# A change to a kernel

A Trainium2 kernel in raw Bass. Each change is traced through the code before it is run; then its result is given, and at the end why.

## The inputs

From the reference program:

~~~python
D_MODEL = 1024
BATCH = 1
SEQ = 256
DEPTH = 1
CHUNK = 64
D_SSM = D_MODEL // 2
SSM_GROUP = 16
N_GROUPS = D_SSM // SSM_GROUP
STATE = 64
N_HEADS = 8
HEAD_DIM = 64
D_ATTN = N_HEADS * HEAD_DIM
D_IN = D_SSM + 3 * D_ATTN
D_FF = 4 * D_MODEL
Q_BLOCK = 128
EPS = 1e-6
DT_MIN = 1e-3
DT_MAX = 1e-1
DEPTH_2 = 2
MLA_HEADS = 8
MLA_NOPE = 64
MLA_ROPE = 32
MLA_V = 64
MLA_Q_RANK = 256
MLA_KV_RANK = 128
NSA_HEADS = 8
NSA_KV_HEADS = 2
NSA_HPG = NSA_HEADS // NSA_KV_HEADS
NSA_HD = 64
NSA_ROT = NSA_HD // 4
L_CMP = 32
S_CMP = 16
CMP_HIDDEN = 128
L_SLC = 64
N_SEL = 16
WINDOW = 512
ROPE_THETA = 500000.0
D_FF_2 = 2816
ALPHA = (2 * DEPTH_2) ** 0.25
BETA = (8 * DEPTH_2) ** -0.25
LN_EPS = 1e-5
RMS_EPS = 1e-6
NEG = -1e30
BIG = 1e30
SPLITS = (MLA_Q_RANK, MLA_KV_RANK, MLA_ROPE, NSA_HEADS * NSA_HD, 6 * NSA_KV_HEADS * NSA_HD, 3 * NSA_HEADS, D_MODEL, D_MODEL)
D_IN_2 = sum(SPLITS)
_drawn_inputs = setup_inputs
def setup_inputs(seed=0):
    out = dict(first_inputs(seed))
    for name, value in second_inputs(seed + 1).items():
        if name != "x":
            out[name + "_2"] = value
    return out
def setup_inputs(seed=0):
    import zlib
    import numpy as np
    out = dict(_drawn_inputs(seed))
    spreads = {}
    factors = {'norm_mix': 5.144,
     'A_re': 64.0,
     'A_im': 3.159,
     'log_dt': 3.368,
     'B_re': 4.492,
     'B_im': 4.495,
     'C_re': 4.512,
     'C_im': 4.514,
     'b_glu': 8.0,
     'b_gate': 8.0,
     'norm_mlp': 3.25,
     'norm_final': 2.691,
     'q_norm_g_2': 8.0,
     'kv_norm_g_2': 8.0,
     'cmp_pe_k_2': 8.0,
     'cmp_k_w1_2': 3.432,
     'cmp_k_b1_2': 37.444,
     'cmp_k_w2_2': 3.366,
     'cmp_pe_v_2': 6.732,
     'cmp_v_b1_2': 8.0}
    for name, (base, spread) in spreads.items():
        noise = np.random.default_rng([zlib.crc32(name.encode()), seed]).standard_normal(out[name].shape)
        drawn = base * np.exp(spread * noise) if base else spread * noise
        out[name] = __import__('jax').numpy.asarray(drawn.astype(out[name].dtype))
    for name, factor in factors.items():
        out[name] = (out[name] * factor).astype(out[name].dtype)
    return out
~~~

## The kernel

This version passes the check below. Parts that the changes do not touch are left out, as marked.

~~~python
from contextlib import ExitStack
import numpy as np
import concourse.bass as bass
from concourse import mybir
F32 = mybir.dt.float32
F32R = mybir.dt.float32r
BF16 = mybir.dt.bfloat16
ALU = mybir.AluOpType
ACT = mybir.ActivationFunctionType
AX = mybir.AxisListType
P = 128
T = 256
NTT = T // P
D = 1024
KD = D // P
# ... lines 16 to 19 left out
STATES = 64
NG = 32
ST = NG * STATES // P
# ... lines 23 to 25 left out
SLAB = 2048
WCOLS = SLAB // KD
# ... lines 28 to 53 left out
for _name, _rows in (("norm_mix", 8), ("norm_mlp", 8), ("norm_final", 8), ("D_skip", 4), ("b_glu", 4),
# ... lines 55 to 57 left out
ROWS1 = _n
# ... lines 59 to 61 left out
                     ("ln_f2_b", 8), ("q_norm_g", 2), ("kv_norm_g", 1), ("cmp_k_b1", 1), ("cmp_v_b1", 1),
                     ("cmp_pe_k", 16), ("cmp_pe_v", 16)):
    ROW2[_name] = _n
    _n += _rows
# ... lines 66 to 72 stand in the diff
        ang = np.arange(T, dtype=np.float32)[:, None] * inv[None, :].astype(np.float32)
        cos, sin = np.cos(ang).astype(np.float32), np.sin(ang).astype(np.float32)
        c, s = np.ones((rows, T), np.float32), np.zeros((rows, T), np.float32)
        perm = np.zeros((rows, rows), np.float32)
        half = rot // 2
# ... lines 78 to 91 left out
def plan():
    slabs, used, last = [], [0, 0, 0, 0], [1, 2]
    def oldest():
        return 3 - sum(last)
    def add(what, part, slot=None):
# ... lines 97 to 162 left out
def hybrid_ssm_attention_kernel(nc, a, out):
    slabs, where = plan()
    for n, (_, _, slot, _u) in enumerate(slabs):
# ... lines 166 to 168 left out
    loads_so_far, total = [], [0, 0, 0, 0]
    for what, part, slot, _u in slabs:
        total[slot] += num_loads(what, part)
        loads_so_far.append(total[slot])
    with ExitStack() as ctx:
        def sb(name, shape, dt=F32):
            return ctx.enter_context(nc.sbuf_tensor(name, shape, dt))
        def sem(name):
            return ctx.enter_context(nc.semaphore(name))
        banks = ctx.enter_context(nc.psum_tensor("bank", [P, 8, 512], F32))
        bank = [banks[:, i, :] for i in range(8)]
        raw = sb("raw", [P, 4, SLAB])
        wh = sb("wh", [P, 4, SLAB], F32R)
        wl = sb("wl", [P, 4, SLAB], F32R)
        res = sb("res", [P, KD, T])
        tmp = sb("tmp", [P, KD, T])
        sq = sb("sq", [P, KD, T])
        u_parts = sb("u_parts", [P, KD, 2, T], F32R)
        uh, ul = u_parts[:, :, 0, :], u_parts[:, :, 1, :]
# ... lines 188 to 203 left out
        vec1 = sb("vec1", [P, ROWS1])
        vec2 = sb("vec2", [P, LAYERS, ROWS2])
        cmp_w2 = sb("cmp_w2", [P, LAYERS, 2, 2, HD])
        ident = sb("ident", [P, P])
        identb = sb("identb", [P, P], BF16)
        causal = sb("causal", [P, P], BF16)
        earlier = sb("earlier", [P, P], BF16)
# ... lines 211 to 226 left out
        raw_full = [sem(f"raw_full{i}") for i in range(4)]
        rounded = [sem(f"rounded{i}") for i in range(4)]
        split = [sem(f"split{i}") for i in range(4)]
        used = [sem(f"used{i}") for i in range(4)]
        dve_chain, act_chain, pool_chain = sem("dve_chain"), sem("act_chain"), sem("pool_chain")
        dve_n, act_n, pool_n = [0], [0], [0]
# ... lines 233 to 238 left out
        tr_ready = sem("tr_ready")
# ... lines 240 to 245 left out
        norm_out = sem("norm_out")
        norm_v = sem("norm_v")
        small_h, small_out = sem("small_h"), sem("small_out")
        tok_half = sem("tok_half")
        tok_stats = sem("tok_stats")
        tok_root = sem("tok_root")
        tok_scale = sem("tok_scale")
# ... lines 253 to 258 stand in the diff
        bank_zero = sem("bank_zero")
        seeded = sem("seeded")
        ffn_act = sem("ffn_act")
        gate_half, gate_sum = sem("gate_half"), sem("gate_sum")
# ... lines 263 to 270 left out
        def chain(eng, count, s, ins):
            count[0] += 1
            ins.then_inc(s, 1)
            eng.wait_ge(s, count[0])
        def slab_view(buf, slot, kt, c):
            return buf[:, slot, 0:kt * c].rearrange("p (k c) -> p k c", c=c)
# ... lines 277 to 280 left out
        def slab_loads(what, part, slot):
            def one(w_cols, kt, c):
                return [(slab_view(raw, slot, kt, c), w_cols)]
# ... lines 284 to 336 left out
        def sp_slab(sp, n, part=None, more=0):
            what, p0, slot, u = slabs[n]
            part = p0 if part is None else part
            if not (isinstance(more, int) and u + more == 0):
                sp.wait_ge(split[slot], more + u)
            for dst, src in slab_loads(what, part, slot):
                sp.dma_start(dst, src).then_inc(raw_full[slot], 16)
# ... lines 344 to 366 left out
        def act_round(act, n, more=0):
            what, part, slot, u = slabs[n]
            act.wait_ge(raw_full[slot], more * 16 + 16 * loads_so_far[n])
            if not (isinstance(more, int) and u + more == 0):
                act.wait_ge(used[slot], more + u)
            for src, dst in zip(slab_pieces(raw, n, False), slab_pieces(wh, n, True)):
                ins = act.copy(dst, src)
            ins.then_inc(rounded[slot], 1)
        def dve_split(dve, n, more=0):
            what, part, slot, u = slabs[n]
            dve.wait_ge(rounded[slot], more + u + 1)
            for src, upper, dst in zip(slab_pieces(raw, n, False), slab_pieces(wh, n, True), slab_pieces(wl, n, True)):
                ins = dve.tensor_tensor(dst, src, upper.bitcast(F32), ALU.subtract)
            ins.then_inc(split[slot], 1)
        def act_round_half(act, n, j):
            _w, _p, slot, u = slabs[n]
            if j == 0:
                act.wait_ge(raw_full[slot], 16 * loads_so_far[n])
                act.wait_ge(used[slot], u)
            c = slice(j * SLAB // 2, (j + 1) * SLAB // 2)
            ins = act.copy(wh[:, slot, c], raw[:, slot, c])
            if j == 1:
                ins.then_inc(rounded[slot], 1)
        def dve_split_quarter(dve, n, j):
            _w, _p, slot, u = slabs[n]
            if j == 0:
                dve.wait_ge(rounded[slot], u + 1)
# ... lines 394 to 396 left out
            if j == 3:
                ins.then_inc(split[slot], 1)
        def pe_slab(pe, n, more=0):
            slot, u = slabs[n][2:]
            pe.wait_ge(split[slot], more + u + 1)
            return slot
        def mm3(pe, o, wa, wb, xa, xb, start, stop, swap=False):
            for n, (w, x) in enumerate(((wa, xa), (wa, xb), (wb, xa))):
                if swap:
                    w, x = x, w
                mm = pe.matmul(o, w, x, start=start and n == 0, stop=stop and n == 2, skip_group_check=True)
            return mm
        zeros_t = zero_w[:, :].rearrange("p (a c) -> p a c", a=1).to_broadcast([P, T // P, P])
        def zero_bank(pe, b):
            for c in range(2):
                mm = pe.matmul(bank[b][:, c * T:(c + 1) * T], zero_w[:, :], zeros_t, start=c == 0, stop=True,
                               skip_group_check=True)
# ... lines 414 to 420 left out
        def rows_pe(pe, slot, b0, xh, xl, k0, j):
# ... lines 422 to 425 left out
            mm.then_inc(used[slot], 1)
        def rows_two(pe, b0, j, wait_a, wait_b):
# ... lines 428 to 435 left out
            mm.then_inc(used[slot_a], 1)
# ... lines 437 to 439 left out
            rows_part(pe, slot_b, b0, *b, 1, 1).then_inc(used[slot_b], 1)
        def ffn_pe(pe, n0, iters, has_up, ih0, j):
            per = 3 if has_up else 2
            net = net_index(j)
            def up_half(n, more, b, by_tile=False, turn=None):
# ... lines 445 to 460 left out
                mm.then_inc(used[slot], 1)
# ... lines 462 to 553 left out
        def seed(act, j, b0, scale, tt):
            if b0 == 4:
                act.wait_ge(bank_zero, (j - 1) // 3 + 1)
            else:
                act.wait_ge(norm_out, parts_count(j - 1, 1, 1))
# ... lines 559 to 563 left out
        def ffn_act_engine(act, n0, iters, has_up, ih0, j, scale):
            net = net_index(j)
            def epilogue(what, n, i, more, between=None):
# ... lines 567 to 569 left out
                if what == "up" and isinstance(i, int) and i == iters - 1:
                    act.wait_ge(tile_done, net + 1)
                    act.copy(up_z[:, 0, :], bank[6][:, T:2 * T]).then_inc(tile_half, 1)
                    act.wait_ge(used[slot], more + u + 1)
                    act.copy(up_z[:, 1, :], bank[7][:, T:2 * T]).then_inc(up_half_out, 1)
                    return
                if not has_up and isinstance(i, int) and i == iters - 1:
                    act.wait_ge(hid_ready, i + ih0)
                    act.wait_ge(tile_done, net + 1)
                    act.copy(gate_z[:, 0, :], bank[4][:, T:2 * T]).then_inc(tile_half, 1)
                    between()
                    act.wait_ge(used[slot], more + u + 1)
                    act.copy(gate_z[:, 1, :], bank[5][:, T:2 * T]).then_inc(gate_half, 1)
                    return
                act.wait_ge(used[slot], more + u + 1)
                if what == "up":
                    act.copy(up_z, halves(6)[1]).then_inc(up_half_out, 1)
# ... lines 587 to 590 left out
                act.copy(gate_z, halves(b)[1]).then_inc(gate_half, 1)
# ... lines 592 to 598 left out
            def round_product(b):
                act.wait_ge(hid_turned, net + 1)
                act.copy(hh[:, :, :], two(bank[b])).then_inc(hid_step, 1)
# ... lines 602 to 623 left out
        def ffn_dve_engine(dve, n0, iters, has_up, ih0, j):
            net = net_index(j)
            def epilogue(what, n, i, more, between=None):
# ... lines 627 to 668 left out
                if has_up and isinstance(i, int) and i == iters - 1:
# ... lines 670 to 683 left out
                    dve.tensor_tensor(lastl[:, 1, :], hid[:, 1, :], lasth[:, 1, :].bitcast(F32), ALU.subtract).then_inc(hid_ready, 1)
# ... lines 685 to 691 left out
                else:
                    if what == "down":
                        slot, u = slabs[n][2:]
                        dve.wait_ge(used[slot], more + u + 1)
# ... lines 696 to 703 left out
                dve.tensor_tensor(xl, hid[:, :, :], xh.bitcast(F32), ALU.subtract).then_inc(hid_ready, 1)
            def lower_product(b):
                dve.wait_ge(hid_step, 2 * ih0 + 2)
                dve.tensor_tensor(hl[:, :, :], two(bank[b]), hh[:, :, :].bitcast(F32), ALU.subtract).then_inc(hid_ready, 1)
# ... lines 708 to 730 left out
        y_tok = sq[:, :, :].rearrange("p k t -> p (k t)").rearrange("p (a d) -> p a d", a=NTT)
        gain_t, bias_t = (tmp[:, :, :].rearrange("p k t -> p (k t)")[:, i * D:(i + 1) * D] for i in range(2))
        def feats(x, half):
            return x[:, half * 512:(half + 1) * 512].rearrange("p (a c) -> p a c", a=2)
        def z_sums(j, tt, half):
            return bank[Z_BANK[j] + 2 * tt + half]
# ... lines 737 to 744 stand in the diff
        START_BANKS = (6, 2)
        LAST_SLAB = [None, where["out1"] + 3, where["ffn1"] + 2 * SLABS1 - 1]
        for l in range(LAYERS):
            LAST_SLAB += [where[("fa", l)] + 3 * SLABS2 - 1, where[("out2", l)] + 3, where[("fb", l)] + 3 * SLABS2 - 1]
        def out_count(j, tt, half):
# ... lines 750 to 752 left out
        def turn_half(pe, j, tt):
            y = y_tok if j == 1 else res_tok
            for half in range(2):
                pe.wait_ge(tok_out, out_count(j, tt, half))
                for k in range(4 * half, 4 * half + 4):
                    mm = pe.matmul(bank[2 * tt + half][:, (k % 4) * P:(k % 4 + 1) * P], y[:, tt, k * P:(k + 1) * P],
                                   ident[:, :], is_transpose=True, start=k % 4 == 0, stop=True, skip_group_check=True)
                mm.then_inc(turned, 1)
        def big_act(act, j, next_round, eps):
            def round_half(tt):
                c = slice(tt * P, (tt + 1) * P)
                for half in range(2):
                    act.wait_ge(turned, 2 + out_count(j, tt, half))
                    act.copy(uh[:, 4 * half:4 * half + 4, c],
                             bank[2 * tt + half].rearrange("p (k t) -> p k t", k=4)).then_inc(norm_h, 1)
            act.activation(affine[:, 0, 1:2], quarter[:, 1:2], ACT.Sqrt)
            for tt in range(NTT):
# ... lines 770 to 774 left out
                if j == 1:
                    for half in range(2):
                        act.wait_ge(tok_out, out_count(j, tt, half))
                        act.copy(res_tok[:, tt, half * 512:(half + 1) * 512], z_sums(j, tt, half)).then_inc(res_copy_act, 1)
# ... lines 779 to 796 left out
        def big_out(dve, j, rms, tt):
# ... lines 798 to 800 left out
            for half in range(2):
# ... lines 802 to 808 left out
                if rms:
                    ins = dve.scalar_tensor_tensor(out=(y_tok if j == 1 else res_tok)[:, tt, c], in0=z_sums(j, tt, half),
                                                   scalar=affine[:, tt, 0:1], in1=gain_t[:, c], op0=ALU.mult, op1=ALU.mult)
                else:
                    ins = dve.scalar_tensor_tensor(out=res_tok[:, tt, c], in0=y_tok[:, tt, c], scalar=affine[:, tt, 0:1],
                                                   in1=bias_t[:, c], op0=ALU.mult, op1=ALU.add)
                ins.then_inc(tok_out, 1)
        def big_lower(dve, j, tt):
            c = slice(tt * P, (tt + 1) * P)
            for half in range(2):
                k = slice(4 * half, 4 * half + 4)
                dve.wait_ge(norm_h, out_count(j, tt, half))
                dve.tensor_tensor(ul[:, k, c], bank[2 * tt + half].rearrange("p (k t) -> p k t", k=4),
                                  uh[:, k, c].bitcast(F32), ALU.subtract).then_inc(norm_out, 1)
        def big_dve(dve, j, rms, next_split):
# ... lines 824 to 828 left out
                if tt == 0:
                    half_stats(dve, j, 1, 0)
                big_lower(dve, j, tt)
            dve_split(dve, next_split)
# ... lines 833 to 841 stand in the diff
                src = a[g] if j == 2 else a[g][0]
                sp.dma_start(gain_t, src.rearrange("(o d) -> o d", o=1).to_broadcast([P, D])).then_inc(gain_in, 16)
                return
# ... lines 845 to 854 left out
        def keep_clock(pe, n, b):
            for _ in range(n):
                pe.matmul(bank[b][:, 0:T], zero_w[:, :], zeros_t, start=True, stop=True, skip_group_check=True)
# ... lines 858 to 863 left out
        def norm_act(act, idx, tb, kt, scale, y, o_h, meanwhile=None):
# ... lines 865 to 868 left out
            for k in range(kt):
                act.wait_ge(scaled, tb + k + 1)
                act.copy(o_h(k), y(k)).then_inc(small_h, 1)
        def norm_dve(dve, idx, tb, kt, gain, y, o_h, o_l):
            dve.wait_ge(root_done, idx + 1)
            chain(dve, dve_n, dve_chain, dve.reciprocal(rstd[:, :], rstd[:, :]))
            for k in range(kt + 2):
# ... lines 876 to 878 left out
                if k >= 2:
                    dve.wait_ge(small_h, tb + k - 1)
                    dve.tensor_tensor(o_l(k - 2), y(k - 2), o_h(k - 2).bitcast(F32), ALU.subtract).then_inc(small_out, 1)
# ... lines 882 to 887 left out
        def v1(name):
            return lambda k: vec1[:, ROW1[name] + k:ROW1[name] + k + 1]
# ... lines 890 to 904 left out
        col = lambda i: cols1[:, i, :]
        (DT, ADT, TURNS, WHOLE, FRAC, DECAY, AFRAC, SIN1, COS1, ARE, AIM, INV, FRE, FIM, CT) = range(15)
# ... lines 907 to 927 left out
        def wait_used(eng, n):
            slot, c = used_by(n)
            eng.wait_ge(used[slot], c)
        def lin_pe(pe, n, b, ready=None, kt=KD, c=WCOLS, tiles=2, xa=tile_u, xb=tile_l, inc=True):
            slot = pe_slab(pe, n)
            order = [(f, k) for f in range(tiles) for k in range(kt)]
            if ready is not None:
                order.sort(key=lambda x: x[1])
            for f, k in order:
                if ready is not None and f == 0:
                    ready(k)
                mm = mm3(pe, bank[b + f // 2][:, (f % 2) * T:(f % 2 + 1) * T],
                         slab_view(wh, slot, kt, c)[:, k, f * P:(f + 1) * P],
                         slab_view(wl, slot, kt, c)[:, k, f * P:(f + 1) * P],
                         xa(k), xb(k), k == 0 and (f % 2 == 0 or ready is None), k == kt - 1)
            if inc:
                mm.then_inc(used[slot], 1)
            return mm
        def first_tokens(pe, n, b, j=None):
            slot = pe_slab(pe, n)
            w, v = slab_view(wh, slot, KD, WCOLS), slab_view(wl, slot, KD, WCOLS)
            for tt in range(NTT):
# ... lines 950 to 952 left out
                for k in range(KD):
                    if k % 4 == 0 and j is not None:
                        pe.wait_ge(norm_out, parts_count(j, tt, k // 4))
                    mm = mm3(pe, bank[b][:, tt * WCOLS:(tt + 1) * WCOLS], uh[:, k, c], ul[:, k, c], w[:, k, :], v[:, k, :],
                             k == 0, k == KD - 1)
            mm.then_inc(used[slot], 1)
        def pair_tokens(pe, n, b, j):
# ... lines 960 to 962 left out
            for tt in range(NTT):
                c = slice(tt * P, (tt + 1) * P)
                for k in range(KD):
                    if tt == 0 and k == 6:
                        turn_half(pe, j, 1)
                    if k % 4 == 0:
                        pe.wait_ge(norm_out, parts_count(j, tt, k // 4))
                    if tt + 1 < NTT or k + 1 < KD:
                        mm3(pe, two(bank[b + tt]), uh[:, k, c], ul[:, k, c], both(wh, k), both(wl, k), k == 0, k == KD - 1)
                for x, w in ((uh, wl), (ul, wh), (uh, wh)) if tt == NTT - 1 else ():
                    for i, s in enumerate((slot, LEAD)):
                        mm = pe.matmul(two(bank[b + tt])[:, i, :], x[:, KD - 1, c], w[:, s, (KD - 1) * WCOLS:KD * WCOLS],
                                       start=False, stop=True, skip_group_check=True)
                        if x is uh and w is wh:
                            mm.then_inc(used[s], 1)
        def lin_quarter(pe, n, b, j):
# ... lines 979 to 985 left out
            if j == 3:
                mm.then_inc(used[slot], 1)
# ... lines 988 to 1017 left out
        def b1_sp(sp):
            for tt in range(NTT):
                sp.dma_start(res_tok[:, tt, :], a["x"][0].rearrange("(a p) d -> p a d", p=P)[:, tt, :]).then_inc(x_in[tt], 16)
            for n in range(N_FFN1):
                if n == 1:
                    start_vectors(sp, list(ROW1)[5:])
                    sp.dma_start(small[0:ST, 0:2], a["log_dt"][0].rearrange("(s g) -> s g", g=2)).then_inc(vec_in, 16)
                if n == 3:
                    steps_and_c(sp)
                    b_load(sp, 0)
                if n == 4:
                    b_load(sp, 1)
                if n in (6, 7, 8):
# ... lines 1031 to 1036 stand in the diff
            sp.wait_ge(glu_l, 2)
            sp.wait_ge(av_done, HEADS)
            gain_loads(sp, BIG["mlp1"])
            sp.wait_ge(y_done, ST)
# ... lines 1041 to 1047 left out
        def pool_consts(pool):
            def link(ins):
                chain(pool, pool_n, pool_chain, ins)
            link(pool.memset(ident[:, :], 0.0))
            link(pool.affine_select(out=ident[:, :], in_=ident[:, :], compare_op=ALU.not_equal, fill=1.0, base=0,
                                    pattern=[[-1, P]], channel_multiplier=1))
            pool.tensor_copy(identb[:, :], ident[:, :]).then_inc(consts, 1)
# ... lines 1055 to 1073 left out
        def pool_cmp_consts(pool):
            def link(ins):
                chain(pool, pool_n, pool_chain, ins)
# ... lines 1077 to 1079 left out
                                        pattern=[[-1, KVH * N_CMP]], channel_multiplier=1))
            link(pool.memset(own_head[:, :, :], 1.0))
            link(pool.affine_select(out=own_head[:, :, :], in_=own_head[:, :, :], compare_op=ALU.is_ge, fill=0.0, base=0,
                                    pattern=[[-N_CMP, HPG], [-HPG * N_CMP, KVH]], channel_multiplier=1))
# ... lines 1084 to 1089 stand in the diff
                                          pattern=[[0, 2], [1, P]], channel_multiplier=-1)
            for h in range(HEADS):
                pool.wait_ge(ln_done, h + 1)
# ... lines 1093 to 1109 left out
        def b1_pe_start(pe):
            pe.wait_ge(vec_in, N_VEC)
            pe.transpose(bank[0][:, 0:ROWS1], rows_in[0:ROWS1, 0:P], ident[0:ROWS1, 0:ROWS1])
            pe.wait_ge(prep_dve, 1)
            pe.transpose(bank[0][:, 3 * P:3 * P + ST], rows_in[0:ST, 3 * P:4 * P], ident[0:ST, 0:ST]).then_inc(tr_ready, 1)
        def b1_pe_vec2(pe):
            pe.wait_ge(vec2_in, N_VEC2)
            for l in range(LAYERS):
                mm = pe.transpose(bank[7][:, P * l:P * l + ROWS2], rows_later[0:ROWS2, P * l:P * (l + 1)],
                                  ident[0:ROWS2, 0:ROWS2])
            mm.then_inc(vec2_t, 1)
        def b1_dve_start(dve):
            link = lambda ins: chain(dve, dve_n, dve_chain, ins)
# ... lines 1123 to 1133 left out
            for n, tt in enumerate((1, 0)):
# ... lines 1135 to 1137 left out
                dve.tensor_scalar(y_tok[:, tt, 512:], res_tok[:, tt, 512:], affine[:, tt, 0:1], None,
                                  ALU.mult).then_inc((y_dve, y_first)[n], (START_DVE, 1)[n])
            dve.wait_ge(vec_in, N_VEC)
# ... lines 1141 to 1151 stand in the diff
            lre, lim = vec1[:, ROW1["A_re"]:ROW1["A_re"] + ST], vec1[:, ROW1["A_im"]:ROW1["A_im"] + ST]
            link(dve.tensor_scalar(half_b[:, :], vec1[:, ROW1["b_gate"]:ROW1["b_gate"] + 2 * KD], 0.5, None, ALU.mult))
            dve.wait_ge(prep_act, 1)
            TT(col(ADT), lre, col(DT), ALU.mult)
            link(dve.scalar_tensor_tensor(out=col(TURNS), in0=lim, scalar=1.0 / (2 * PI), in1=col(DT), op0=ALU.mult, op1=ALU.mult))
            link(dve.tensor_scalar(col(WHOLE), col(TURNS), ROUND, ROUND, ALU.add, ALU.subtract))
            dve.tensor_tensor(col(FRAC), col(TURNS), col(WHOLE), ALU.subtract).then_inc(prep_dve, 1)
        def b1_dve_factors(dve):
            link = lambda ins: chain(dve, dve_n, dve_chain, ins)
            TT = lambda o, x, y, op: link(dve.tensor_tensor(o, x, y, op))
            lre, lim = vec1[:, ROW1["A_re"]:ROW1["A_re"] + ST], vec1[:, ROW1["A_im"]:ROW1["A_im"] + ST]
            dve.wait_ge(prep_act, 2)
            TT(col(ARE), col(DECAY), col(COS1), ALU.mult)
            link(dve.tensor_scalar(col(ARE), col(ARE), 1.0, None, ALU.subtract))
            TT(col(AIM), col(DECAY), col(SIN1), ALU.mult)
            TT(col(INV), lre, lre, ALU.mult)
            TT(col(CT), lim, lim, ALU.mult)
            TT(col(INV), col(INV), col(CT), ALU.add)
            link(dve.reciprocal(col(INV), col(INV)))
            TT(col(FRE), col(ARE), lre, ALU.mult)
            TT(col(CT), col(AIM), lim, ALU.mult)
            TT(col(FRE), col(FRE), col(CT), ALU.add)
            TT(col(FRE), col(FRE), col(INV), ALU.mult)
            TT(col(FIM), col(AIM), lre, ALU.mult)
            TT(col(CT), col(ARE), lim, ALU.mult)
# ... lines 1177 to 1233 left out
        def dve_phase(dve, i):
# ... lines 1235 to 1237 left out
            dve.tensor_tensor(s, s, c, ALU.subtract).then_inc(ph_ready, 1)
# ... lines 1239 to 1244 left out
        def pe_bu(pe, *tiles):
# ... lines 1246 to 1252 left out
            for part in range(2):
                for s in tiles:
                    i, j = s // 4, s % 4
                    r = slice(32 * j, 32 * j + 32)
                    mm = pe.matmul(bank[s % 2][:, part * T:(part + 1) * T], b_t[part][r, i, :], us[r, i, :], start=True, stop=True,
                                   skip_group_check=True)
# ... lines 1259 to 1300 left out
        def pe_z(pe, h):
# ... lines 1302 to 1310 left out
            pe.matmul(bank[b][:, T:T + P], kT[r, j, P:T], qT[r, j, P:T], start=False, stop=True,
                      skip_group_check=True).then_inc(z_done, 1)
        def pe_tri(pe, h):
# ... lines 1314 to 1318 left out
            for c in (0, T):
                mm = pe.matmul(bank[b][:, c:c + P], identb[:, :], earlier[:, :], start=False, stop=True,
                               skip_group_check=True)
            mm.then_inc(tri_done, 1)
        def pe_av(pe, h):
# ... lines 1324 to 1331 left out
            pe.matmul(bank[6][r, 0:T], v_tok[:, 0, c], at_w[:, 0:T], start=True, stop=True, skip_group_check=True)
            pe.matmul(bank[6][r, P:T], v_tok[:, 1, c], at_w[:, T:T + P], start=False, stop=True,
                      skip_group_check=True).then_inc(av_done, 1)
        def act_softplus(act, h):
            link = lambda ins: chain(act, act_n, act_chain, ins)
# ... lines 1337 to 1349 left out
        def act_o(act, j):
            act.wait_ge(av_done, 2 * j + 2)
            act.copy(bh[:, KS + j, :], bank[6][:, 0:T]).then_inc(o_half, 1)
        def dve_o(dve, j):
            dve.wait_ge(o_half, j + 1)
            dve.tensor_tensor(bl[:, KS + j, :], bank[6][:, 0:T], bh[:, KS + j, :].bitcast(F32), ALU.subtract).then_inc(o_taken, 1)
# ... lines 1356 to 1368 stand in the diff
                    w, v = slab_view(wh, slot, KD, WCOLS)[:, k, :], slab_view(wl, slot, KD, WCOLS)[:, k, :]
                    if g in (6, 7):
                        mm = mm3(pe, o, uh[:, k, c], ul[:, k, c], w, v, f + k == 0, k == KD - 1)
                    else:
                        mm = mm3(pe, o, w[:, c], v[:, c], uh[:, k, :], ul[:, k, :], f + k == 0, k == KD - 1)
            if half != 0:
                mm.then_inc(used[slot], 1)
        def b1_pe(pe):
            pe.wait_ge(consts, 9)
            keep_clock(pe, KC0, 5)
            for g in range(2):
                if g == 0:
                    pe.wait_ge(y_act, START_ACT[0] + START_ACT[1])
                    pe.wait_ge(y_dve, START_DVE)
                    pe.wait_ge(y_first, 1)
                else:
                    b1_pe_start(pe)
                for tt in range(NTT):
                    for k in range(4 * g, 4 * g + 4):
                        mm = pe.matmul(bank[START_BANKS[g] + tt][:, (k % 4) * P:(k % 4 + 1) * P],
                                       y_tok[:, tt, k * P:(k + 1) * P], ident[:, :], is_transpose=True, start=k % 4 == 0,
                                       stop=True, skip_group_check=True)
                mm.then_inc(turned, 1)
            keep_clock(pe, KC2, 5)
            pe_slab1(pe, 0)
            pe_slab1(pe, 1)
            pe_slab1(pe, 2)
            pe_slab1(pe, 3)
# ... lines 1397 to 1456 left out
            pe.wait_ge(bu_free, ST)
            lin_pe(pe, N_UP1, 0, None, KS, 512, 4, *upper(KS))
            pe.wait_ge(w_exp, HEADS)
            lin_pe(pe, N_GLU, 2, lambda k: pe.wait_ge(gelu_l, k // 2 + 1), KS, DS, 4, *upper(0))
# ... lines 1461 to 1466 left out
            lin_pe(pe, N_UP1 + 3, 2, lambda k: pe.wait_ge(glu_l, k // 2 + 1), KS, 512, 4, *upper(0))
# ... lines 1468 to 1471 left out
        def pe_up_first(pe, n, half):
# ... lines 1473 to 1479 left out
            if half == 1:
                mm.then_inc(used[slot], 1)
# ... lines 1482 to 1501 left out
        def act_up(act, n0, r, q):
            p = q // 2
            if q % 2:
                for f in range(2):
                    k = 4 * p + 2 * f
                    act.wait_ge(merged_sum, 4 * r + 2 * p + f + 1)
                    act.copy(uh[:, k:k + 2, :], merged[:, k:k + 2, :]).then_inc(merged_h, 1)
# ... lines 1509 to 1515 left out
        def dve_merge(dve, r, p, read):
# ... lines 1517 to 1520 left out
            for f, k in enumerate(two_tiles):
                dve.wait_ge(merged_h, 4 * r + 2 * p + f + 1)
                dve.tensor_tensor(ul[:, k, :], merged[:, k, :], uh[:, k, :].bitcast(F32), ALU.subtract).then_inc(merged_l, 1)
# ... lines 1524 to 1528 left out
        def act_evict(act, g):
            wait_used(act, N_IN1 + g)
            b = bank[4 + g % 2]
            if g < 2:
                act.copy(us[:, 2 * g:2 * g + 2, :], two(b)).then_inc(lin_free[g % 2], 1)
# ... lines 1534 to 1542 left out
        def b1_act(act):
            link = lambda ins: chain(act, act_n, act_chain, ins)
# ... lines 1545 to 1548 left out
            link(act.activation(y_tok[:, 1, :], res_tok[:, 1, :], ACT.Square, scale=D ** -0.5, accum_out=moments[:, 1, 1:2]))
# ... lines 1550 to 1552 left out
            for n, tt in enumerate((1, 0)):
                act.wait_ge(tok_scale, n + 1)
                act.activation(y_tok[:, tt, 0:512], res_tok[:, tt, 0:512], ACT.Identity,
                               scale=affine[:, tt, 0:1]).then_inc(y_act, START_ACT[n])
            act.wait_ge(raw_full[0], 16)
            for half in range(2):
                c = slice(half * SLAB // 2, (half + 1) * SLAB // 2)
                act.copy(wh[:, 0, c], raw[:, 0, c]).then_inc((first_half, rounded[0])[half], 1)
# ... lines 1561 to 1571 stand in the diff
            act_evict(act, 0)
            act_round(act, 3)
            act.wait_ge(prep_dve, 3)
            act.activation(col(DECAY), col(ADT), ACT.Exp)
            link(act.activation(col(AFRAC), col(FRAC), ACT.Abs))
            act.activation(col(SIN1), col(FRAC), ACT.Sin, scale=2 * PI)
            act.activation(col(COS1), col(AFRAC), ACT.Sin, scale=-2 * PI, bias=quarter[:, 0:1]).then_inc(prep_act, 1)
# ... lines 1579 to 1638 left out
            for i in range(2):
                link(act.activation(us[:, 2 * i:2 * i + 2, :], us[:, 2 * i:2 * i + 2, :], ACT.Gelu_apprx_tanh))
                act.copy(bh[:, 2 * i:2 * i + 2, :], us[:, 2 * i:2 * i + 2, :]).then_inc(gelu_h, 1)
# ... lines 1642 to 1644 left out
            for f in range(KS):
                ins = act.activation(gated[:, f, :], bank[2 + f // 2][:, (f % 2) * T:(f % 2 + 1) * T], ACT.Sigmoid,
                                     bias=v1("b_glu")(f))
                if f % 2:
                    ins.then_inc(glu_sig, 1)
            for i in range(2):
                act.wait_ge(glu_y, i + 1)
                act.copy(bh[:, 2 * i:2 * i + 2, :], us[:, 2 * i:2 * i + 2, :]).then_inc(glu_h, 1)
# ... lines 1653 to 1661 left out
            big_act(act, 1, N_OUT1 + 5, 2)
            ffn_act_engine(act, N_FFN1, SLABS1, False, 0, 2, 0.5)
            big_act(act, 2, N_FFN1 + 2 * SLABS1 + 2, 1)
# ... lines 1665 to 1675 stand in the diff
            b1_dve_factors(dve)
            b1_dve_inputs(dve)
            dve_split(dve, 4)
# ... lines 1679 to 1721 left out
            for i in range(2):
                dve.wait_ge(gelu_h, i + 1)
                dve.tensor_tensor(bl[:, 2 * i:2 * i + 2, :], us[:, 2 * i:2 * i + 2, :], bh[:, 2 * i:2 * i + 2, :].bitcast(F32),
                                  ALU.subtract).then_inc(gelu_l, 1)
# ... lines 1726 to 1734 left out
            for i in range(2):
                dve.wait_ge(glu_h, i + 1)
                dve.tensor_tensor(bl[:, 2 * i:2 * i + 2, :], us[:, 2 * i:2 * i + 2, :], bh[:, 2 * i:2 * i + 2, :].bitcast(F32),
                                  ALU.subtract).then_inc(glu_l, 1)
# ... lines 1739 to 1819 left out
        def b2_sp(sp, l):
            if l == 0:
                sp.wait_ge(y_done, ST)
                sp.dma_start(tables[:, 0:4 * T + 2 * P], a["shape_tables"][:, 0:4 * T + 2 * P]).then_inc(rope_in, 16)
            b2_ffn_sp(sp, l, "fa")
            for n in range(where[("in2", l)] + 1, where[("fb", l)]):
                if n == where[("in2", l)] + 4:
                    sp.wait_ge(split[LEAD], slabs[where[("in2", l)]][3] + 1)
# ... lines 1828 to 1850 left out
        def pe_scores(pe, l, p):
# ... lines 1852 to 1854 left out
            for tt in range(NTT):
                c = unit_cols(tt)
                for e, (q_, k_, _v, _h, _w) in enumerate(pair):
                    pe.matmul(bank[e][:, c], q_(slice(tt * P, (tt + 1) * P)), k_(slice(0, (tt + 1) * P)), start=tt == 0, stop=True,
                              skip_group_check=True)
# ... lines 1860 to 1872 left out
        def pe_values(pe, l, p):
# ... lines 1874 to 1888 left out
            if w == 2:
                if p == HEADS // 2 + 1:
                    pe.wait_ge(ct_taken, l + 1)
                pe.matmul(bank[6][:, 0:T], v_blocks[:, pair[0][3], :], p_cmp_t, start=False, stop=True,
                          skip_group_check=True).then_inc(o_done, 2)
        def out_group(p):
            return p if p < HEADS // 2 else HEADS // 2 + (p - HEADS // 2) // 2
        def b2_pe(pe, l):
# ... lines 1897 to 1900 left out
            for i in range(6):
# ... lines 1902 to 1912 left out
                else:
# ... lines 1914 to 1921 left out
                    mm.then_inc(used[slot], 1)
# ... lines 1923 to 1946 left out
            mm.then_inc(used[slot], 1)
            pe_perm(pe, l, 3)
            pe.wait_ge(small_out, vt + 1)
            def cmp_hidden(i):
                pe.wait_ge(cmp_in[i], 16 * (l + 1))
                pe.wait_ge(x_sum, 2 * l + 2 - i)
                for k in range(16):
                    r = slice(32 * (k % 4), 32 * (k % 4) + 32)
                    mm = pe.matmul(cmp_sums(i)[r, :], x_f[i][:, k, :], cmp_w1[i][:, k, :], start=k < 4, stop=k >= 12,
                                   skip_group_check=True)
# ... lines 1957 to 1977 left out
            mm.then_inc(used[slot], 1)
# ... lines 1979 to 2049 left out
        def act_turned(act, l, p, e):
# ... lines 2051 to 2054 left out
            act.copy(probs_t[2 * (p % 2) + e], bank[2 + e][:, 0:ATT]).then_inc(t_taken, 1)
# ... lines 2056 to 2081 left out
        def b2_act(act, l):
# ... lines 2083 to 2089 left out
            act.copy(vsw, bank[5].rearrange("p (a w d) -> p a w d", a=NTT, w=2)).then_inc(v_read, 1)
            for i in range(6):
# ... lines 2092 to 2104 left out
                if i == 0:
                    act.copy(cq, two(b)).then_inc(norm_in, 2)
                    idx, tb = norms[("q", l)]
                    norm_squares(act, tb, 2, lambda k: cq[:, k, :])
                elif i == 1:
                    act.copy(ckv, b[:, 0:T]).then_inc(norm_in, 1)
                    act.activation(gn_f, b[32:56, T:2 * T], ACT.Tanh, scale=0.5).then_inc(gn_in, 1)
                    act.copy(kpe, b[0:ROPE_M, T:2 * T])
                    act.copy(kpe_rot, b[HD:QK_M, T:2 * T]).then_inc(lin2[1], 1)
# ... lines 2114 to 2121 left out
                elif i == 4:
                    act.copy(rope_raw[r % 2][:, 0, :], b[:, 0:T])
                    act.copy(vc, b[:, T:2 * T]).then_inc(lin2[0], 2)
                else:
                    act.copy(rope_raw[r % 2], two(b)).then_inc(lin2[1], 1)
# ... lines 2127 to 2134 left out
            act.copy(ctok[1], cmp_sums(1)).then_inc(ctok_in, 1)
            act.wait_ge(tok_done, l + 1)
            for tt in range(NTT):
                act.copy(vm[:, tt, :], bank[4 + tt][:, :]).then_inc(lin2[tt], 1)
            act.wait_ge(cmp_done, 2 * l + 2)
            act.copy(ctok[0], cmp_sums(0)).then_inc(ctok_in, 1)
# ... lines 2141 to 2149 left out
            for b in range(2):
                for e in range(2):
                    act.copy(km[0:HD, 4 * b + e:4 * b + e + 3:2, :], two(bank[b])[e * HD:(e + 1) * HD]).then_inc(km_k, 1)
# ... lines 2153 to 2157 left out
            for s in range(NP + 2):
# ... lines 2159 to 2168 left out
                if s >= 2 and group_ends(s - 2):
                    act.wait_ge(o_done, NU * l + 2 * (s - 1))
                    act.copy(bh[:, out_group(s - 2), :], bank[6][:, 0:T]).then_inc(o2_half, 1)
# ... lines 2172 to 2222 left out
        def b2_dve(dve, l):
# ... lines 2224 to 2289 left out
            dve.tensor_tensor(s3, s3, bc3(c_sums[:, 0, :]), ALU.subtract).then_inc(cs_shift, 1)
# ... lines 2291 to 2299 left out
            for s in range(NP + 2):
# ... lines 2301 to 2311 left out
                if s >= 2 and group_ends(s - 2):
                    dve.wait_ge(o2_half, 8 * l + out_group(s - 2) + 1)
                    dve.tensor_tensor(bl[:, out_group(s - 2), :], bank[6][:, 0:T], bh[:, out_group(s - 2), :].bitcast(F32),
                                      ALU.subtract).then_inc(o2_taken, 1)
# ... lines 2316 to 2404 left out
~~~

## The check

Each version is built for the chip and then run in the instruction-level simulator with its race detector on. The run must end, and the outputs must be finite and agree with the reference within bounds. A version can fail by a data race, a semaphore race, a deadlock, NaN or inf, wrong values, a read of memory that it has not written, or a refusal by the build. The simulator fills memory that was never written with NaN and refuses most reads of bytes that still belong to an earlier tile.

## Change 1, to the kernel above

~~~diff
--- before.py
+++ after.py
@@ -66,7 +66,7 @@
 ROWS2 = _n
 SLABS1 = FF1 // (2 * P)
 SLABS2 = FF2 // (2 * P)
-KC0, KC1, KC2 = 15, 8, 10
+KC0, KC1, KC2 = 15, 8, 5
 def shape_tables():
     def rope(rot, rows, at):
         inv = 1.0 / (np.float32(THETA) ** (np.arange(0, rot, 2, dtype=np.float32) / np.float32(rot)))
@@ -253,6 +253,7 @@
         tok_out = sem("tok_out")
         y_act, y_dve = sem("y_act"), sem("y_dve")
         turned = sem("turned")
+        first_split, next_half, next_split = sem("first_split"), sem("next_half"), sem("next_split")
         first_half, y_first = sem("first_half"), sem("y_first")
         gain_in = sem("gain_in")
         res_copy_act = sem("res_copy_act")
@@ -737,8 +738,6 @@
         def turned_tile(k):
             b = START_BANKS[k // 4]
             return banks[:, b:b + 2, (k % 4) * P:(k % 4 + 1) * P]
-        def scaled_tile(k):
-            return tmp[:, k % 4, :]
         def by_half(tile):
             return tile.rearrange("p (a t) -> p a t", a=NTT)
         Z_BANK = {j: 4 if j in (1, 4, 7) else 0 for j in range(1, 9)}
@@ -833,9 +832,9 @@
         def start_parts(dve):
             for k in range(KD):
                 dve.wait_ge(norm_v, k + 1)
-                v = scaled_tile(k)
-                chain(dve, dve_n, dve_chain, dve.tensor_copy(uh[:, k, :], v))
-                dve.tensor_tensor(ul[:, k, :], v, uh[:, k, :].bitcast(F32), ALU.subtract).then_inc(norm_out, 1)
+                dve.scalar_tensor_tensor(out=by_half(ul[:, k, :]), in0=turned_tile(k), scalar=v1("norm_mix")(k),
+                                         in1=by_half(uh[:, k, :].bitcast(F32)), op0=ALU.mult,
+                                         op1=ALU.subtract).then_inc(norm_out, 1)
         def gain_loads(sp, j):
             g, b = {1: ("norm_mlp", None), 2: ("norm_final", None)}.get(j, ({3: "ln_f1", 4: "ln_mix", 5: "ln_f2"}[3 + j % 3],) * 2)
             if b is None:
@@ -1031,6 +1030,8 @@
                     later_vectors(sp, n - 6)
                 if n == 12:
                     cmp_weights(sp)
+                if slabs[n][2:] == (0, 1):
+                    sp.wait_ge(first_split, 1)
                 sp_slab(sp, n)
             n0 = N_FFN1
             sp_slab(sp, n0)
@@ -1084,6 +1085,9 @@
             pool.affine_select(out=own_head[:, :, :], in_=own_head[:, :, :], compare_op=ALU.is_ge, fill=0.0, base=N_CMP - 1,
                                pattern=[[N_CMP, HPG], [HPG * N_CMP, KVH]], channel_multiplier=-1).then_inc(cmp_consts, 1)
         def b1_pool(pool):
+            pool.wait_ge(rounded[0], 1)
+            c = slice(SLAB // 2, SLAB)
+            pool.tensor_tensor(wl[:, 0, c], raw[:, 0, c], wh[:, 0, c].bitcast(F32), ALU.subtract).then_inc(split[0], 1)
             def keep_earlier_keys(t):
                 v = t.rearrange("p (a b) -> p a b", b=P)[:, 0:3:2, :]
                 return pool.affine_select(out=v, in_=v, compare_op=ALU.is_gt, fill=0.0, base=0,
@@ -1141,11 +1145,14 @@
             dve.tensor_copy(rows_in[0:ST, 3 * P:4 * P].rearrange("p (g s) -> p g s", g=2),
                             small[0:ST, 0:2].rearrange("p (g o) -> p g o", o=1).to_broadcast([ST, 2, STATES])).then_inc(prep_dve, 1)
             dve.wait_ge(first_half, 1)
-            c = slice(0, SLAB // 2)
-            dve.tensor_tensor(wl[:, 0, c], raw[:, 0, c], wh[:, 0, c].bitcast(F32), ALU.subtract)
-            dve.wait_ge(tr_ready, 1)
-            link(dve.tensor_copy(vec1[:, :], bank[0][:, 0:ROWS1]))
-            dve.tensor_copy(col(CT), bank[0][:, 3 * P:3 * P + ST]).then_inc(prep_dve, 1)
+            for q in range(2):
+                c = slice(q * SLAB // 4, (q + 1) * SLAB // 4)
+                ins = dve.tensor_tensor(wl[:, 0, c], raw[:, 0, c], wh[:, 0, c].bitcast(F32), ALU.subtract)
+                if q == 0:
+                    dve.wait_ge(tr_ready, 1)
+                    link(dve.tensor_copy(vec1[:, :], bank[0][:, 0:ROWS1]))
+                    dve.tensor_copy(col(CT), bank[0][:, 3 * P:3 * P + ST]).then_inc(prep_dve, 1)
+            ins.then_inc(first_split, 1)
         def b1_dve_params(dve):
             link = lambda ins: chain(dve, dve_n, dve_chain, ins)
             TT = lambda o, x, y, op: link(dve.tensor_tensor(o, x, y, op))
@@ -1356,13 +1363,24 @@
         def pe_slab1(pe, g, half=None):
             n, b = N_IN1 + g, 4 + g % 2
             slot = slabs[n][2]
+            if g < 2:
+                for k in range(KD):
+                    if g == 0:
+                        pe.wait_ge(norm_out, k + 1)
+                    if k == 0:
+                        pe.wait_ge((first_split, next_split)[g], 1)
+                    if k == KD // 2:
+                        pe_slab(pe, n)
+                    for f in range(2):
+                        c = slice(f * P, (f + 1) * P)
+                        mm = mm3(pe, bank[b][:, f * T:(f + 1) * T], slab_view(wh, slot, KD, WCOLS)[:, k, c],
+                                 slab_view(wl, slot, KD, WCOLS)[:, k, c], uh[:, k, :], ul[:, k, :], f + k == 0, k == KD - 1)
+                mm.then_inc(used[slot], 1)
+                return
             if half != 1:
                 pe_slab(pe, n)
                 if g >= 2:
                     pe.wait_ge(lin_free[g % 2], g // 2)
-            if g == 0:
-                lin_pe(pe, n, b, lambda k: pe.wait_ge(norm_out, k + 1))
-                return
             for f in (0, 1) if half is None else (half,):
                 o, c = bank[b][:, f * T:(f + 1) * T], slice(f * P, (f + 1) * P)
                 for k in range(KD):
@@ -1561,11 +1579,13 @@
             act.wait_ge(prep_dve, 2)
             for k in range(KD):
                 act.wait_ge(turned, k // 4 + 1)
-                if k >= 4:
-                    act.wait_ge(norm_out, k - 3)
-                act.activation(by_half(scaled_tile(k)), turned_tile(k), ACT.Identity,
+                act.activation(by_half(uh[:, k, :]), turned_tile(k), ACT.Identity,
                                scale=v1("norm_mix")(k)).then_inc(norm_v, 1)
-            act_round(act, 1)
+            slot = slabs[1][2]
+            act.wait_ge(raw_full[slot], 16 * loads_so_far[1])
+            for half in range(2):
+                c = slice(half * SLAB // 2, (half + 1) * SLAB // 2)
+                act.copy(wh[:, slot, c], raw[:, slot, c]).then_inc((next_half, rounded[slot])[half], 1)
             act.wait_ge(prep_dve, 2)
             act.activation(col(DT), col(CT), ACT.Exp).then_inc(prep_act, 1)
             act_round(act, 2)
@@ -1665,11 +1685,13 @@
         def b1_dve(dve):
             link = lambda ins: chain(dve, dve_n, dve_chain, ins)
             b1_dve_start(dve)
-            dve.wait_ge(rounded[0], 1)
-            c = slice(SLAB // 2, SLAB)
-            dve.tensor_tensor(wl[:, 0, c], raw[:, 0, c], wh[:, 0, c].bitcast(F32), ALU.subtract).then_inc(split[0], 1)
             start_parts(dve)
-            dve_split(dve, 1)
+            slot = slabs[1][2]
+            for half in range(2):
+                dve.wait_ge((next_half, rounded[slot])[half], 1)
+                c = slice(half * SLAB // 2, (half + 1) * SLAB // 2)
+                dve.tensor_tensor(wl[:, slot, c], raw[:, slot, c], wh[:, slot, c].bitcast(F32),
+                                  ALU.subtract).then_inc((next_split, split[slot])[half], 1)
             b1_dve_params(dve)
             dve_split(dve, 2)
             dve_split(dve, 3)
~~~

### Trace

1. Hunks in order.
 - `KC2` drops from 10 to 5: the number of `keep_clock` matmuls into bank 5.
 - Three semaphores are added: `first_split`, `next_half`, `next_split`.
 - `scaled_tile` (a view of `tmp`) is removed.
 - `start_parts`: the DVE now reads `turned_tile(k)` (PSUM banks 6,7 or 2,3) and `uh`, and writes `ul`. The `tensor_copy` into `uh` is gone.
 - `b1_sp`: a wait on `first_split` before the slab with (slot, use) = (0, 1).
 - `b1_pool`: the subtraction of the second half of slot 0, which raises `split[0]`.
 - `b1_dve_start`: the first half in two quarters, then `first_split`.
 - `pe_slab1`: a new branch for g < 2, banks 4 and 5.
 - `b1_act`: writes `uh` directly, drops the `norm_out` wait, and rounds slab 1 in halves.
 - `b1_dve`: the slot 0 second half is removed, and slab 1 is split in halves.

2. `KC2`. `keep_clock(pe, KC2, 5)` writes bank 5 from TensorE, and `pe_slab1(pe, 1)` later writes bank 5 from TensorE with start at `f + k == 0`. The Trainium skill says matmuls complete in program order. Five or ten makes no difference to values.

3. Can the DVE start block deadlock? The DVE raises `prep_dve` to 1, waits `first_half`, subtracts columns 0..511, and waits `tr_ready`. PE reaches `tr_ready` in `b1_pe_start` after `vec_in` and `prep_dve` 1. `first_half` comes from ACT after `tok_scale` 2 and `raw_full[0]` 16, neither needing PE in printed lines. The DVE then copies `vec1` and `CT` (`prep_dve` 2), subtracts 512..1023 and raises `first_split`. The q = 0 subtraction carries no increment, but the DVE is strict FIFO and q = 1 carries it. No cycle appears.

4. Does the SP wait cover `raw` in slot 0? For (0, 1), SP waits `first_split` 1 (DVE half read) and, in `sp_slab`, `split[0]` 1 (Pool half read). Both halves are covered. The comparison with a tuple needs slabs to hold tuples; the append is left out. The `vec_in` loads visible in `b1_sp` are issued at n = 1 (and `steps_and_c` at n = 3), ahead of a second load of slot 0 in a four-slot ring, so SP's wait does not appear to hold back its own supplier.

5. Pool subtraction. It waits `rounded[0]` 1, which ACT raises on its second half copy; ACT waited for `raw_full[0]`, so `raw` and `wh` are written. All operands are in SBUF, as GpSimd requires. Is `split[0]` now a semaphore race, with Pool raising it first and the DVE later? The DVE's second increment needs `rounded[0]` 2. ACT's second round waits `used[0]` 1, which PE raises in `pe_slab1(pe, 0)` after `pe_slab` waited `split[0]` 1. The increments are ordered. The same chain orders Pool's write of `wl` before the DVE's overwrite. `rounded[0]` needs no Pool work done later in `b1_pool`, so far as the printed lines show.

6. `pe_slab1`, g = 0: at k = 0 it waits `norm_out` 1 and `first_split` 1, reading k = 0..3 of `wh`/`wl`, columns 0..1023. At k = 4 `pe_slab` waits `split[0]` 1 for columns 1024..2047. At k = 7 `norm_out` 8. g = 1 waits `next_split` for the first half and `split` for the second. For f = 1, k = 0, start is false: `first_mm` at f = 0 cleared the whole bank, so T..2T-1 overwrites. `used[slot]` is raised once per slab, as `lin_pe` did.

7. Slab 1 halves. ACT raises `next_half`, then `rounded[slot]`; the DVE waits each and raises `next_split`, then `split[slot]`. SP's reuse wait on `split[slot]` follows both DVE reads by FIFO. This closes for a first use.

8. Operand legality and values of `ul`. `scalar_tensor_tensor` has in0 in PSUM, in1 in SBUF and a `[P,1]` scalar in SBUF: one PSUM tensor input, as VectorE allows. ACT computes fma(x, scale, 0) in fp32 and rounds into `uh`; the DVE forms x·scale - `uh`. `vec1` is ready for ACT by `prep_dve` 2, and the DVE wrote it itself behind `chain`. The DVE waits `norm_v` k+1, so `uh[:, k]` is written. PE's `norm_out` wait covers `uh` through `norm_v`. Values agree.

9. Who reads the turned banks, and when? Formerly ACT alone read `turned_tile(k)`; the DVE read `scaled_tile(k)` in `tmp`. Now both read PSUM. `turned_tile(k)` takes `banks[:, b:b + 2, (k % 4) * P:(k % 4 + 1) * P]`, so tiles 0..3 all lie in banks 6 and 7, in different columns, over all 128 partitions; tiles 4..7 lie in banks 2 and 3.

 First trip: ACT reads tile 0 from banks 6,7 and raises `norm_v` to 1. The DVE passes `norm_v >= 1` and reads tile 0 from banks 6,7. ACT's next iteration, k = 1, waits only `turned` 1, already met, and reads tile 1 from banks 6,7. The removed `act.wait_ge(norm_out, k - 3)` would not have covered k = 1 anyway, and nothing replaces it. So ACT on tile 1 and the DVE on tile 0 are in the same banks and quadrants with nothing between them.

 Middle trip: k = 5, ACT on banks 2,3 with the DVE on tile 4 of banks 2,3. The DVE orders itself behind ACT for its own tile only. Last: ACT on tile 7, the DVE on tile 6, again banks 2,3.

10. Does read against read matter? The Trainium skill's PSUM page says two engines on one bank × quadrant at once raise `PSUM_COLLISION`, ScalarE read with VectorE read included, even at disjoint columns, and readers mostly get wrong data. Elsewhere the printed code orders such pairs: `big_act` waits `tok_out` before `act.copy(res_tok..., z_sums(j, tt, half))`, although the DVE only read that bank to write `y_tok`. The start block now has no such order.

11. Remaining: `norm_out` 8 still precedes PE's later reuse of banks 2,3,6,7, and now covers the DVE reads. `tmp` loses a user only.

12. The semaphore chains, values and shapes close. What stays open is the unordered ACT and DVE access to banks 6,7 from k = 1 and 2,3 from k = 5. It arises in the normal schedule, since ACT starts the next tile just as `norm_v` releases the DVE. The forecast is a PSUM bank conflict, found before any output is compared; the remaining doubt is whether the check flags a pair of reads.

Verdict before the run: it fails with a data race (chance of passing: 20 in 100).

### Result

The version failed with a data race.

~~~text
PsumBankConflict: PSUM bank conflict (core 0): DVE READ(bank) and the earlier Activation READ(bank) both use PSUM bank 6, partitions 0-31, and nothing orders them: the earlier instruction is Activation instruction #17 and engine DVE is only synchronized with Activation instructions through #14.
Prior Instruction I-668 : ACT Activation wait:S[turned]>=1 out=[dt.float32r@u_parts_set+1536:[[4096, 128], [1, 256]]] in=[dt.float32@bank_set+3456:[[4096, 128], [512, 2], [1, 128]], 0, dt.float32@vec1_set+3:[[80, 128], [1, 1]], 0] func=ActivationFunctionType.Identity  update:S[norm_v]++1
Current Instruction I-2378 : DVE TensorScalarPtr wait:S[norm_v]>=1 out=[dt.float32r@u_parts_set+256:[[4096, 128], [1, 256]]] in=[dt.float32@bank_set+3072:[[4096, 128], [512, 2], [1, 128]], dt.float32@vec1_set:[[80, 128], [1, 1]], dt.float32@u_parts_set:[[4096, 128], [1, 256]]] op0=AluOpType.mult reverse0=False op1=AluOpType.subtract reverse1=False apply_transpose=False is_tensor_scalar_addr=False is_scalar_tensor_tensor=True is_tensor_tensor_scan=False negate_second_output=False  update:S[norm_out]++1
~~~

## Trying a fix

Step 9 found this: Activation reads tile 1 (`bank_set+3456`, scalar `vec1_set+3`) while DVE reads tile 0 (`bank_set+3072`) in bank 6. A repair can hold ACT's tile k until `norm_out` reaches k, except at k = 4, where the banks change.

~~~diff
--- before.py
+++ after.py
@@ -1580,4 +1580,6 @@
             for k in range(KD):
                 act.wait_ge(turned, k // 4 + 1)
+                if k % 4:
+                    act.wait_ge(norm_out, k)
                 act.activation(by_half(uh[:, k, :]), turned_tile(k), ACT.Identity,
                                scale=v1("norm_mix")(k)).then_inc(norm_v, 1)
~~~

`norm_v` orders DVE behind ACT for one tile, and `norm_out` now orders ACT behind DVE for the next. At k = 4 ACT uses banks 2 and 3 while DVE may still use 6 and 7. No cycle arises: the wait at k needs only DVE's tile k - 1, whose `norm_v` is already raised. What remains is a fault the first one hid, in the Pool half of slot 0 or the guard that compares `slabs[n][2:]` with a tuple. Chance of passing: 85 in 100.

The patched version passed the check.

The patched version passed; it was not run on a chip. The patch cures the fault: each wait orders two reads of one bank pair, and none stands at k = 4. It gives up ACT's overlap with the DVE inside a pair. The try's "Activation reads tile 1" is false: `bank_set+3456` is 3072 + 3*128 and `vec1_set+3` is column 3, so ACT reads tile 3. The Pool and slot 0 hunks passed only with the rest.

## Why change 1 failed

The Trainium skill's PSUM page gives the rule: two engines on one bank and quadrant must be ordered, reads included, even at disjoint columns. Before the change only ACT read these tiles in PSUM; the DVE read `scaled_tile(k)` in `tmp`.

A chip could return wrong data where the reads overlap: the page measured ScalarE-read with VectorE-read raising `PSUM_COLLISION`, mostly with wrong data. This kernel on a chip is not run.

The trace in hindsight. Step 9 decided it: it saw that all four tiles share banks 6 and 7 and that nothing replaces ACT's removed wait. Step 10 supplied the rule that read against read counts. Step 9 walked tile 1 against tile 0; the checker reported ACT's tile 3 against the DVE's tile 0, a pair just as unordered.

One detail of step 4 does not fit the printed code: `oldest()` returns `3 - sum(last)` with `last` starting as `[1, 2]`, which picks among slots 0 to 2. The rotation is therefore likely not a four-slot ring, and slot 0 may be loaded again as early as n = 3. The loads at n = 1 and n = 3 are still issued ahead of that slab's wait, so the step's conclusion is not upset.

Steps 3, 4, 5 and 11 rested partly on left-out lines, as did step 10's comparison, whose surrounding waits are not all printed. The result settles step 12's doubt: the checker does flag two reads. The split and semaphore hunks stand unchanged in the patched version, so they raised nothing that fails the check there.

To carry over. When a change moves an engine's read from SBUF to a PSUM tile that another engine also uses, list which tiles share a bank and a quadrant, and check that every access of one engine there is ordered against the other's, reads and disjoint columns included.
